# A change to a kernel

A Trainium2 kernel in raw Bass. Each change is traced through the code before it is run; then its result is given, and at the end why.

## The inputs

From the reference program:

~~~python
D_MODEL = 1024
BATCH = 1
SEQ = 1024
DEPTH = 1
DEC_BATCH = 8
DEC_SEQ = 8
PAST_LEN = 512
PAGE_SIZE = 128
HEAD_DIM = 64
N_MIXERS = 4
GROUP_W = D_MODEL // N_MIXERS
GROUP_HEADS = GROUP_W // HEAD_DIM
CHUNK = 128
Q_BLOCK = 128
CMP_LEN = 32
CMP_STRIDE = 16
CMP_HID = 128
SEL_LEN = 64
SEL_TOPK = 16
WINDOW = 512
CONV_W = 3
N_EXPERTS = 16
N_GROUPS = 4
EXP_PER_GROUP = N_EXPERTS // N_GROUPS
TOP_K = 2
D_EXPERT = D_MODEL // 4
FORGET_BIAS_INIT = 2.0
LN_EPS = 1e-5
SCALE = HEAD_DIM ** -0.5
NEG = -1e30
BIG = 1e30
DEEPNORM_ALPHA = (2 * DEPTH) ** 0.25
DEEPNORM_BETA = (8 * DEPTH) ** -0.25
SPLIT_SIZES = (GROUP_W, GROUP_W, GROUP_W, GROUP_W, GROUP_W, GROUP_HEADS, GROUP_W, 6 * HEAD_DIM, 3 * GROUP_HEADS, GROUP_W, GROUP_W, GROUP_W)
P_IN = sum(SPLIT_SIZES)
kernel_name = 'hybrid_gmlp_fox_nsa_conv_moe_step'
f32 = jnp.float32
~~~

The reference program's inputs, by name, type and shape:

~~~text
x_prompt: float32 [1, 1024, 1024]
x_sample: float32 [8, 8, 1024]
cache_fox_kv: float32 [1, 40, 128, 2, 4, 64]
cache_fox_logf: float32 [1, 40, 128, 4]
cache_nsa_kv: float32 [1, 40, 128, 4, 64]
state_nsa_win: float32 [1, 8, 512, 2, 64]
state_conv: float32 [1, 8, 2, 256]
page_table: int32 [8, 4]
w_in: float32 [1, 1024, 2704]
fox_b_f: float32 [1, 4]
gmlp_w_s: float32 [1, 4, 128, 128]
gmlp_b_s: float32 [1, 4, 128]
nsa_cmp_pe: float32 [1, 2, 32, 64]
nsa_cmp_w1: float32 [1, 2, 2048, 128]
nsa_cmp_w2: float32 [1, 2, 128, 64]
conv_w: float32 [1, 3, 256]
w_out: float32 [1, 1024, 1024]
ln_g: float32 [1, 2, 1024]
ln_b: float32 [1, 2, 1024]
w_router: float32 [1024, 16]
w_exp_gate: float32 [1, 16, 1024, 256]
w_exp_up: float32 [1, 16, 1024, 256]
w_exp_down: float32 [1, 16, 256, 1024]
~~~

## The kernel

This version passes the check below. Parts that the changes do not touch are left out, as marked.

~~~python
from contextlib import ExitStack
import concourse.bass as bass
from concourse import mybir
ALU = mybir.AluOpType
ACT = mybir.ActivationFunctionType
F32 = mybir.dt.float32
BF16 = mybir.dt.bfloat16
I32 = mybir.dt.int32
AX = mybir.AxisListType
P = 128
NEG = -1e30
LN_EPS = 1e-5
def build(nc, x_prompt, x_sample, cache_fox_kv, cache_fox_logf, cache_nsa_kv, state_nsa_win, state_conv,
# ... lines 14 to 17 left out
    SEQ, D = x_prompt.shape[1], x_prompt.shape[2]
# ... lines 19 to 21 left out
    KD = D // P
# ... lines 23 to 43 left out
    with ctx:
        def sb(name, shape, dt=F32):
            return ctx.enter_context(nc.sbuf_tensor(name, shape, dt))
        def sem(name):
            return ctx.enter_context(nc.semaphore(name))
        psum_all = ctx.enter_context(nc.psum_tensor("psum_all", [P, 8, 512], F32))
        psum = [psum_all[:, i, :] for i in range(8)]
        def banks(i, n):
            return psum_all[:, i:i + n, :].rearrange("p i n -> p (i n)")
        arena = sb("arena", [P, 46124])
        def at(off, *dims, part=P):
# ... lines 55 to 57 left out
            v = arena[0:part, off:off + n]
            names = " ".join(f"d{i}" for i in range(len(dims)))
            return v.rearrange(f"p ({names}) -> p {names}", **{f"d{i}": d for i, d in enumerate(dims)}) if len(dims) > 1 else v
        R_X = 0
        R_W = R_X + KD * TOK
# ... lines 63 to 65 left out
        R_UV = R_XR + 2 * D + 2 * 512
# ... lines 67 to 77 left out
        x_rows = at(R_XR, 2, D)
        xT = at(R_X, KD, TOK)
        w_buf = at(R_W, 2, KD * 512)
        uv = at(R_UV, TILES, 2 * GW)
        qk_rows = at(R_XR + 2 * D, 2, 2 * GW)
# ... lines 83 to 214 left out
        kcvc_T = at(R_X, 2, UNIT // 2, NU + 2)
# ... lines 216 to 225 left out
        fox_cache = at(R_X, 4 * NPG, 2 * GW)
# ... lines 227 to 241 left out
        o_m = at(R_NQ + D, 4, GW)
        o_nsa = at(R_NQ + D + 4 * GW, 2, DH)
        o_coef = at(R_NQ + D + 4 * GW + 2 * DH, 2, H)
# ... lines 245 to 297 left out
        ALPHA = 2 ** 0.25
        NE, F = w_router.shape[1], w_exp_gate.shape[3]
        EG = 4
        layer = at(R_W, TILES, D)
        R_WO = R_W + TILES * D
        wo = at(R_WO, KD, D)
        x1T = at(R_X, KD, TOK)
        x_res = at(R_NR, 2, D)
        mix_T = at(R_NR + 2 * D, 2, 2, P)
        ln_row = [at(R_NR + 2 * D + 4 * P, 2, D), at(R_WO + 2 * KD * F + F // P * D, 2, D)]
# ... lines 308 to 331 left out
        normed = sem("normed")
        x1_turned = sem("x1_turned")
        x1T_dve = sem("x1T_dve")
        x1T_act = sem("x1T_act")
        logits_done = sem("logits_done")
        rmax_ready = sem("rmax_ready")
        rexp_ready = sem("rexp_ready")
        TOP_K = 2
        MAX_SLOTS = (TOP_K * TOK + NE * (P - 1)) // P
        MIN_SLOTS = -(-TOP_K * TOK // P)
        NSL = MAX_SLOTS + 1
        x1_dram = nc.dram_tensor("x1_scratch", [TOK, D], F32, kind="Internal").ap()
        y_dram = nc.dram_tensor("slot_rows", [NSL, P, D], F32, kind="Internal").ap()
        slot_tok = sb("slot_tok", [P, NSL], I32)
        slot_gate = sb("slot_gate", [P, NSL])
        slot_of = sb("slot_of", [P, TOP_K * TILES], I32)
        T_UPTO, T_LAST = NSL, NSL + NE
        table = sb("table", [1, NSL + NE + 2], I32)
        free = [R_R1 + 3 * TILES + NE]
        def more(*dims):
            off = free[0]
            n = 1
            for d in dims:
                n *= d
            free[0] += n
            assert free[0] <= R_SK
            return at(off, *dims)
        no_rows = at(R_UV, D)
        no_rows_ready = sem("no_rows_ready")
        rest_cleared = sem("rest_cleared")
        lo_hot = at(R_UV, TOP_K * TILES, P)
        hot = more(TOP_K, TILES, NE)
        picked = more((TILES + 1) * NE // 2).bitcast(BF16).rearrange("p (t e) -> p t e", e=NE)
        ones_bf, tri_bf = more(P // 2).bitcast(BF16), more(P // 2).bitcast(BF16)
        pair_sums = more(TILES * EG, 6)
        le16 = more(NE, NE)
        le16_x = more(NE, NE)
        over = more(NE, TILES - 1)
        n_tiles, upto, alt16 = more(NE), more(NE), more(NE)
        pos16 = more(TILES, NE)
        pos_x = more(TOP_K * TILES, NE)
        pos, lo_pos, hi_cnt = [more(TOP_K * TILES) for _ in range(3)]
        ge_tile = more(TOP_K * TILES, NSL + 1)
        hi_hot = more(TOP_K * TILES, NSL)
        slot_vals = more(TOP_K * TILES, 2 * NSL)
        iota_f = more(P)
        iota_p = more(NSL + 1)
        tok_f = more(TILES)
        gate2 = more(TOP_K, TILES)
        e_cmp = more(NSL, NE - 1)[0:1]
        e_f = more(NSL + NE + 2)[0:1]
        N_EW = 3
        R_EW = [R_WO + i * KD * D for i in range(N_EW)]
        loads_of = [len(range(i, NE, N_EW)) for i in range(N_EW)]
        x_slot = at(R_X, D)
        xT_slot = at(R_X + 2 * D, KD, P)
# ... lines 388 to 393 stand in the diff
        EW_FIRST = [0, 16, 16]
        picked_ready = sem("picked_ready")
        ranked = sem("ranked")
        hots_ready = sem("hots_ready")
        slots_done = sem("slots_done")
        slots_ready = sem("slots_ready")
        x1_stored = sem("x1_stored")
        xs_in = sem("xs_in")
        tok_now = sb("tok_now", [P, 1], I32)
        tok_set = sem("tok_set")
        xs_turned = sem("xs_turned")
        xs_dve = sem("xs_dve")
        xs_act = sem("xs_act")
        hid_done = sem("hid_done")
        sil_ready = sem("sil_ready")
        h_ready = sem("h_ready")
        h_turned = sem("h_turned")
# ... lines 411 to 417 stand in the diff
        def last_tile(eng):
            return eng.value_load(table[0:1, T_LAST:T_LAST + 1], min_val=MIN_SLOTS - 1, max_val=MAX_SLOTS - 1)
        consts_ready = sem("consts_ready")
        x_loaded = [sem(f"x_loaded{i}") for i in range(2)]
        w_loaded = [sem(f"w_loaded{i}") for i in range(2)]
        w_half_loaded = sem("w_half_loaded")
        small_loaded = sem("small_loaded")
        turned = sem("turned")
        turn_copied = sem("turn_copied")
        proj_done = sem("proj_done")
        proj_copied = sem("proj_copied")
        dve_step = sem("dve_step")
        var_ready = sem("var_ready")
        lnv_ready = sem("lnv_ready")
        rstd_ready = sem("rstd_ready")
        v_ready = sem("v_ready")
        zg_done = sem("zg_done")
        zg_used = sem("zg_used")
        ws_turned = sem("ws_turned")
        ws_copied = sem("ws_copied")
        ws_masked = sem("ws_masked")
        z_used = sem("z_used")
        out_sem = sem("out_stored")
        outs_n = [0]
        GROUPS = [(A_U, 512), (B_Q, 512), (B_V, GW + H), (C_Q, GW), (C_KV, 6 * DH + 12)]
        LOADS = [[(c, w)] for c, w in GROUPS] + [[(D_H + f * P, P), (D_C + f * P, P), (D_B + f * P, P)]
                                                 for f in range(2)]
        NRG = len(GROUPS)
        N_ROWJ = NRG * TILES
        CHUNKS = [(0, 512), (512, 512), (SEQ, NS)]
        def w_view(g):
            n = sum(w for _, w in LOADS[g])
            return w_buf[:, g % 2, 0:KD * n].rearrange("p (k n) -> p k n", k=KD)
        def tok0(t):
            return t * P
        def halves(t, w):
            return [(0, 0, w)] if t < NT else [(0, 0, w // 2), (NS, w // 2, w - w // 2)]
        def w_last_use(g):
            return (g + 1) * TILES if g < NRG else N_ROWJ + 9 * (g - NRG + 1)
        k_stored = [sem(f"k_stored{i}") for i in range(2)]
        lf_past_in = sem("lf_past_in")
        def tail(sp):
            sp.wait_ge(k_stored[0], 16 * ((TILES + 1) // 2))
            sp.wait_ge(k_stored[1], 16 * (TILES // 2))
            sp.wait_ge(out_sem, 16 * outs_n[0])
            sp.wait_ge(conv_stored, 16 * 2 * (1 + NB))
        pool_step = sem("pool_step")
        ws_s_ready = sem("ws_s_ready")
        ws_loaded = sem("ws_loaded")
        def gate_rows(pe, t):
            n = rows_of[t]
            bank = psum[4 + t % 2]
            pe.wait_ge(v_ready, t + 1)
            if t == 0:
                pe.wait_ge(ws_masked, 1)
                pe.wait_ge(turn_copied, 2 * TILES - 1)
# ... lines 474 to 494 left out
        def copy_units(copy, src, u0):
            n = src.shape[-1] // UNIT
            for c in range(2):
                for odd in range(2):
                    ins = copy(kcvc_T[odd * DH:(odd + 1) * DH, c, :, u0:u0 + n],
                               src[c * DH:(c + 1) * DH, :].rearrange("p (u r o) -> p o r u", r=UNIT // 2, o=2)[:, odd])
            return ins
        def bank_units(copy, q):
            return copy_units(copy, psum[4 + q % 2], q * (512 // UNIT))
        def copy_keys(eng, copy, k):
# ... lines 505 to 508 left out
            return copy(KTs[0:rows, k % 4, :], psum[4 + k % 2][0:rows, :])
        act_step = sem("act_step")
        y_stored = sem("y_stored")
        def load_expert(sp, e, i):
            def src(w):
                return (w[0, e] if isinstance(e, int) else w[0, bass.ds(e, 1)].rearrange("o a b -> (o a) b")
# ... lines 515 to 518 left out
            sp.dma_start(at(R_EW[i] + KD * 2 * F, F // P, D), src(w_exp_down)).then_inc(ew_in[i], 16)
        block = ctx.enter_context(nc.Block())
        @block.sync
        def _(sp):
# ... lines 523 to 599 left out
            def load_pages(cache, dst, n, first, done):
                with sp.Fori(0, n // NPG) as i:
                    table = [sp.value_load(pages[0:1, bass.ds(i * NPG + (first + k), 1)], min_val=0, max_val=NPOOL - 1)
                             for k in range(NPG)]
                    for k, page in enumerate(table):
                        sp.dma_start(dst[:, bass.ds(i * NPG + k, 1), :], cache[bass.ds(page, 1)]).then_inc(done, 16)
# ... lines 606 to 667 left out
            sp.wait_ge(xs_in, 16)
            load_expert(sp, 2, 2)
            sp.wait_ge(no_rows_ready, 1)
            sp.wait_ge(down_done, 2)
            with sp.Fori(last_tile(sp) + 1, NSL) as t:
                sp.dma_start(y_dram[bass.ds(t, 1)].rearrange("s p d -> (s p) d"), no_rows[:]).then_inc(rest_cleared, 16)
            def next_expert(turn, i):
                done = sp.value_load(table[0:1, bass.ds(turn * N_EW + (T_UPTO + i), 1)], min_val=0, max_val=MAX_SLOTS)
                done, arrived = sp.to_reg(done + 1), sp.to_reg(turn * 48 + (48 + EW_FIRST[i]))
                sp.wait_ge(down_done, done)
                sp.wait_ge(ew_in[i], arrived)
                load_expert(sp, turn * N_EW + (N_EW + i), i)
            with sp.Fori(0, NE // N_EW - 1) as turn:
# ... lines 681 to 692 left out
        def _(pool):
# ... lines 694 to 714 left out
            pool.affine_select(out=causal_T[:], in_=zeros_bf[:], compare_op=ALU.is_ge, fill=NEG, base=0,
                               pattern=[[1, P]], channel_multiplier=-1).then_inc(split_consts, 1)
            pool.affine_select(out=far_T[:], in_=zeros_bf[:], compare_op=ALU.is_gt, fill=NEG, base=0,
                               pattern=[[-1, P]], channel_multiplier=1).then_inc(split_consts, 1)
            pool.memset(cmp_m[:], 0.0).then_inc(pool_step, 1)
            pool.memset(same[:], 1.0).then_inc(pool_step, 1)
            pool.memset(later[:], 1.0).then_inc(pool_step, 1)
            pool.memset(spread[:], 0.0).then_inc(pool_step, 1)
            pool.memset(lf_new[:], 1.0).then_inc(pool_step, 1)
            pool.wait_ge(pool_step, 9)
            pool.affine_select(out=cmp_m[:], in_=cmp_m[:], compare_op=ALU.is_ge, fill=NEG, base=1 - CMP_LEN,
                               pattern=[[P, NT], [-UNIT, NC_P]], channel_multiplier=1).then_inc(masks_ready, 1)
            pool.affine_select(out=any_cmp[:], in_=ones[:, 0:1], compare_op=ALU.is_ge, fill=0.0, base=1 - CMP_LEN,
                               pattern=[[0, 1]], channel_multiplier=1).then_inc(masks_ready, 1)
            pool.affine_select(out=later[:, PAST - P:PAST], in_=later[:, PAST - P:PAST], compare_op=ALU.is_gt, fill=0.0,
                               base=0, pattern=[[-1, P]], channel_multiplier=1).then_inc(masks_ready, 1)
            pool.affine_select(out=same[:], in_=same[:], compare_op=ALU.is_ge, fill=0.0, base=0,
                               pattern=[[-TN, NB], [-1, TN]], channel_multiplier=1).then_inc(masks_ready, 1)
            for g in range(2):
                base = -4 * TN * g
                pool.affine_select(out=spread[:, g, :], in_=spread[:, g, :], compare_op=ALU.not_equal, fill=1.0,
                                   base=base, pattern=[[-TN, 4], [0, H], [-1, TN]], channel_multiplier=1
                                   ).then_inc(masks_ready, 1)
                pool.affine_select(out=lf_new[:, g, :], in_=lf_new[:, g, :], compare_op=ALU.is_ge, fill=0.0,
                                   base=base, pattern=[[-TN, 4], [0, H], [0, TN]], channel_multiplier=1
                                   ).then_inc(masks_ready, 1)
            pool.wait_ge(masks_ready, 8)
            pool.affine_select(out=same[:], in_=same[:], compare_op=ALU.is_ge, fill=0.0, base=TN - 1,
                               pattern=[[TN, NB], [0, TN]], channel_multiplier=-1).then_inc(masks_ready, 1)
            for g in range(2):
                pool.affine_select(out=lf_new[:, g, :], in_=lf_new[:, g, :], compare_op=ALU.is_ge, fill=0.0,
                                   base=4 * TN * g, pattern=[[TN, 4], [0, H], [1, TN]], channel_multiplier=-1
                                   ).then_inc(masks_ready, 1)
            pool.iota(iota_i[:], pattern=[[1, P]], base=0, channel_multiplier=0).then_inc(masks_ready, 1)
            pool.iota(tok_i[:], pattern=[[P, TILES]], base=0, channel_multiplier=1).then_inc(masks_ready, 1)
            pool.wait_ge(ws_copied, 1)
            pool.affine_select(out=ws_T[:], in_=ws_T[:], compare_op=ALU.is_ge, fill=0.0, base=0,
                               pattern=[[0, H], [1, P]], channel_multiplier=-1).then_inc(ws_masked, 1)
            pool.memset(ws_s[:], 0.0).then_inc(pool_step, 1)
            pool.wait_ge(pool_step, 10)
            pool.wait_ge(ws_masked, 1)
            for b in range(NB):
                pool.dma_start(ws_s[TN * b:TN * b + TN, :, TN * b:TN * b + TN], ws_T[0:TN, :, 0:TN]
                               ).then_inc(ws_s_ready, 16)
            pool.wait_ge(z_used, 12)
            pool.wait_ge(conv_stored, 16 * 2 * (1 + NB))
            pool.memset(nsa_shift, 0.0).then_inc(rows_cleared, 1)
            def gather_x1(col, n):
                pool.tensor_copy(tok_now[:], slot_tok[:, col]).then_inc(tok_set, 1)
                pool.wait_ge(x1_stored, 16 * TILES)
                pool.wait_ge(tok_set, n)
                pool.indirect_dma_start(x_slot[:], None, x1_dram,
                                        bass.IndirectOffsetOnAxis(ap=tok_now[:], axis=0)).then_inc(xs_in, 16)
            pool.wait_ge(slots_ready, 1)
            gather_x1(slice(0, 1), 1)
            last = last_tile(pool)
            rest = pool.value_load(table[0:1, T_LAST + 1:T_LAST + 2], min_val=1, max_val=NSL - MIN_SLOTS)
# ... lines 772 to 777 stand in the diff
            for i in range(N_EW):
                pool.wait_ge(ew_in[i], 48 * loads_of[i] + EW_FIRST[i])
            pool.wait_ge(ys_stored, stored)
            pool.wait_ge(rest_cleared, cleared)
            rows = y_dram.rearrange("s p d -> (s p) d")
            for t in range(TILES):
                n = rows_of[t]
                for k in range(TOP_K):
                    c = k * TILES + t
                    pool.indirect_dma_start(y_pair[0:n, t, k, :], None, rows,
                                            bass.IndirectOffsetOnAxis(ap=slot_of[0:n, c:c + 1], axis=0)
                                            ).then_inc(yp_in[t], 16)
            for t in range(1, TILES, 2):
                n = rows_of[t]
                v = layer[0:n, t, :]
                pool.wait_ge(gained, t + 1)
                pool.tensor_tensor(v, v, ln_row[1][0:n, 1, :], ALU.add).then_inc(odd_normed, 1)
        @block.scalar
        def _(act):
            act.dma_start(ws_rows, gmlp_w_s[0].rearrange("h t s -> t h s")).then_inc(ws_loaded, 16)
            act.dma_start(bs[:, 0, :], gmlp_b_s[0].rearrange("h t -> t h"),
                          allow_slow_non_contiguous=True).then_inc(small_loaded, 16)
            for b in range(NB):
                act.dma_start(bs[TN * b:TN * b + TN, 1, :], gmlp_b_s[0, :, 0:TN].rearrange("h t -> t h"),
                              allow_slow_non_contiguous=True).then_inc(small_loaded, 16)
            act.dma_start(bias_f[:], fox_b_f[0].partition_broadcast(P)).then_inc(small_loaded, 16)
            for f in range(2):
                act.dma_start(cw[:, f, :], conv_w[0, :, f * P:(f + 1) * P].rearrange("j p -> p j"),
                              allow_slow_non_contiguous=True).then_inc(small_loaded, 16)
            for f in range(2):
                for b in range(NB):
                    act.dma_start(z_s[:, f, b, 0:2], state_conv[0, b, :, f * P:(f + 1) * P].rearrange("j p -> p j"),
                                  allow_slow_non_contiguous=True).then_inc(small_loaded, 16)
            for t in range(TILES):
                act.wait_ge(proj_done, t + 1)
                n = rows_of[t]
                for p0, c0, cn in halves(t, 2 * GW):
                    ins = nc.scalar.activation(uv[0:n, t, c0:c0 + cn], psum[t % 4][p0:p0 + n, 0:cn], ACT.Gelu_apprx_tanh)
                ins.then_inc(proj_copied, 1)
            act.wait_ge(var_ready, TILES + 1)
            nc.scalar.activation(ln_stat[:, :, :, 1], ln_stat[:, :, :, 1], ACT.Ln, bias=lnc[:, 0:1]).then_inc(lnv_ready, 1)
            act.wait_ge(lnv_ready, 1)
            nc.scalar.activation(ln_stat[:, :, :, 1], ln_stat[:, :, :, 1], ACT.Exp, scale=-0.5).then_inc(rstd_ready, 1)
            j = TILES
            for g in range(1, NRG):
                for t in range(TILES):
                    n, w = rows_of[t], GROUPS[g][1]
                    act.wait_ge(proj_done, j + 1)
                    if g == 1 and t >= 2:
                        act.wait_ge(turned, TILES + t - 1)
                        act.wait_ge(k_stored[t % 2], 16 * (t // 2))
                    if g == 1 and t < 2:
                        act.wait_ge(ws_turned, 1)
                    if g == 3:
                        act.wait_ge(turned, 2 * TILES + max(t - 1, 0))
                        if t < 2:
# ... lines 834 to 843 left out
                    if g == 3 and t < NT:
                        nc.scalar.copy(qk_rows[:, t % 2, :].rearrange("p (h b d) -> p h b d", h=H, b=2),
                                       ps[:, 0:GW].rearrange("p (h d) -> p h d", h=H).unsqueeze(2).to_broadcast([P, H, 2, DH])
                                       ).then_inc(proj_copied, 1)
                    else:
                        for p0, c0, cn in halves(t, w):
                            rows = min(cn, out.shape[-1] - c0)
                            ins = nc.scalar.copy(out[:, c0:c0 + rows], ps[p0:p0 + n, 0:rows])
                            if rows < cn:
                                ins = nc.scalar.copy(b_f[0:n, :, t], ps[p0:p0 + n, rows:cn])
# ... lines 854 to 865 left out
            for f in range(2):
                if f:
                    act.wait_ge(z_used, 3)
                for c, (c0, cn) in enumerate(CHUNKS):
                    act.wait_ge(proj_done, N_ROWJ + 9 * f + c + 1)
                    nc.scalar.copy(dh_T[c], psum[(N_ROWJ + 9 * f + c) % 4][:, 0:cn]).then_inc(proj_copied, 1)
# ... lines 872 to 877 left out
            def sum_exps(i):
                (k0, k1), n = stat_keys(i)
                act.wait_ge(st_max, i + 1)
                for x, (first, col) in enumerate(zip((k0, k1), stat_cols(i))):
                    S = banks(4 * (i % 2) + 2 * x, 2)[:, first * P:n * P]
# ... lines 883 to 892 left out
            def exp_work(u):
# ... lines 894 to 906 left out
                else:
                    w = 1024 if with_win(u) else 512
                    nc.scalar.activation(PW[:, u % 4].rearrange("p b n -> p (b n)")[:, 0:w],
                                         banks(2 * (u % 3), 2)[:, 0:w], ACT.Exp).then_inc(w_exp, 1)
            for u in range(N_WK):
                exp_work(u)
            for q in range(1, 2 + NB, 2):
                act.wait_ge(cc_turned, q + 1)
                bank_units(nc.scalar.copy, q).then_inc(cc_act, 1)
            act.wait_ge(comp_done, 2)
            act.wait_ge(conv_stored, 16 * 2 * (1 + NB))
            for c in range(2):
                ins = nc.scalar.copy(hid_bias[:, c:c + 1], psum[c][:, NU:NU + 1])
# ... lines 920 to 923 left out
                                     bias=hid_bias[:, c:c + 1]).then_inc(hid_ready, 1)
            act.wait_ge(cmp_proj, 1)
            nc.scalar.copy(cmpT_k[:, 0:NCB], psum[2][0:DH, 0:NCB])
            nc.scalar.copy(cmp_v_p[0:NC_P, :], psum[3][0:NC_P, 0:DH])
            nc.scalar.copy(cmp_v_s[0:NC_S], psum[4][0:NC_S, 0:NB * DH].rearrange("p (b d) -> p b d", b=NB)
                           ).then_inc(cmp_kv, 1)
            for qt in range(NT + 1):
                if qt < NT:
                    act.wait_ge(c_shifted, qt + 1)
                    v = P_buf[:, qt % 2, 0:H * NC_P]
                    nc.scalar.activation(v, v, ACT.Exp).then_inc(c_exp, 1)
                if qt >= 1:
                    act.wait_ge(c_turned, qt)
                    if qt >= 3:
                        act.wait_ge(c_out, qt - 2)
                    nc.scalar.copy(PT_buf[0:NC_P, (qt - 1) % 2, 0:512], psum[4 + (qt - 1) % 2][0:NC_P, :]
                                   ).then_inc(c_pt, 1)
            k = 0
            for u, (br, g) in enumerate(sjobs):
                while k < len(units) and units[k][0] == u:
                    if k % 2:
                        copy_keys(act, nc.scalar.copy, k).then_inc(kt_act, 1)
                    k += 1
                act.wait_ge(smax_ready, u + 1)
                if u >= 2:
                    act.wait_ge(sp_turned, u - 1)
                    act.wait_ge(so_done, u - 1)
                w = NC_S if br == "cmp" else SW
                nc.scalar.activation(Ps[:, u % 2, 0:w], banks(2 * (u % 2), 2)[:, 0:w], ACT.Exp,
                                     bias=s_stat[:, u % 2, 0:1], accum_out=s_stat[:, u % 2, 1:2]).then_inc(sp_ready, 1)
            steps = [1]
            def link(ins):
                steps[0] += 1
                ins.then_inc(act_step, 1)
                act.wait_ge(act_step, steps[0])
            def deviation(i, t):
                n, m = rows_of[t], TILES * i + t
                st = ln2_s[0:n, t, :] if i else ln_s[0:n, t % 2, :]
                act.wait_ge(mean_ready, m + 1)
                link(nc.scalar.activation(banks(2 * (m % 2), 2)[0:n, :], layer[0:n, t, :], ACT.Square, bias=st[:, 1:2],
                                          accum_out=st[:, 2:3]))
                nc.scalar.activation(st[:, 2:3], st[:, 2:3], ACT.Sqrt, bias=lnc[0:n, 0:1], scale=1.0 / D).then_inc(std_ready, 1)
            def after_turn(t):
                n = rows_of[t]
                act.wait_ge(x1_turned, t + 1)
                nc.scalar.copy(x1T[:, 0:4, tok0(t):tok0(t) + n],
                               psum[6][:].rearrange("p (k n) -> p k n", k=4)[:, :, 0:n]).then_inc(x1T_act, 1)
            act.wait_ge(ys_ready, 1)
            for t in range(TILES + 1):
                if t < TILES:
                    deviation(0, t)
                if t >= 1:
                    after_turn(t - 1)
            act.wait_ge(rmax_ready, 1)
            pv = probs[:].rearrange("p t e -> p (t e)")
            nc.scalar.activation(pv, pv, ACT.Exp).then_inc(rexp_ready, 1)
# ... lines 980 to 1001 stand in the diff
                    store_rows(t)
# ... lines 1003 to 1013 stand in the diff
                v = layer[0:n, t, :]
                act.wait_ge(scale_ready, t + 1)
                nc.scalar.activation(v, v, ACT.Identity, scale=ln2_s[0:n, t, 3:4], bias=ln2_s[0:n, t, 0:1]).then_inc(scaled, 1)
            for t in range(TILES + 1):
                if t < TILES:
                    deviation(1, t)
                if t >= 1:
                    scale(t - 1)
        @block.tensor
        def _(pe):
            def turn_x(t):
                n = rows_of[t]
                pe.wait_ge(x_loaded[t % 2], 16 * (t // 2 + 1))
                if t >= 2:
                    pe.wait_ge(turn_copied, t - 1)
                for k in range(KD):
                    ins = nc.tensor.transpose(psum[4 + 2 * (t % 2) + k // 4][:, (k % 4) * P:(k % 4) * P + n],
                                              x_rows[0:n, t % 2, k * P:(k + 1) * P], ident[0:n, 0:n])
                ins.then_inc(turned, 1)
            def project_rows(g, t):
                j = g * TILES + t
                n, w = rows_of[t], GROUPS[g][1]
                if (g, t) == (0, 0):
                    pe.wait_ge(w_half_loaded, 16)
                elif t == 0:
                    pe.wait_ge(w_loaded[g % 2], w_count(g))
                if g == 0:
                    pe.wait_ge(turn_copied, t + 1)
                if j >= 4:
                    pe.wait_ge(proj_copied, j - 3)
                wv = w_view(g)
                for k in range(KD):
                    if (g, t, k) == (0, 0, KD // 2):
                        pe.wait_ge(w_loaded[0], w_count(0))
                    for p0, c0, cn in halves(t, w):
                        ins = nc.tensor.matmul(psum[j % 4][p0:p0 + n, 0:cn], xT[:, k, tok0(t):tok0(t) + n],
                                               wv[:, k, c0:c0 + cn], start=(k == 0), stop=(k == KD - 1),
                                               tile_position=(0, p0) if t == NT else None, skip_group_check=(t == NT))
                ins.then_inc(proj_done, 1)
            def turn_rows(g, t):
                e = {1: 1, 3: 2, 4: 3}[g] * TILES + t
                n = rows_of[t]
                pe.wait_ge(proj_copied, g * TILES + t + 1)
                pe.wait_ge(turn_copied, e - 1)
                if e == 2 * TILES:
                    pe.wait_ge(zg_used, TILES)
                A, B = psum[4 + 2 * (e % 2)], psum[5 + 2 * (e % 2)]
                I = ident[0:n, 0:n]
                if g == 1:
                    for pair in range(2):
                        for bank, c in ((A, 0), (B, GW)):
                            ins = nc.tensor.transpose(bank[:, pair * P:pair * P + n],
                                                      qk_rows[0:n, t % 2, c + pair * P:c + (pair + 1) * P], I)
                elif g == 3:
                    for h in range(H):
                        q = qk_rows[0:n, t % 2, h * DH:(h + 1) * DH]
# ... lines 1070 to 1124 left out
            def stat_scores(i):
# ... lines 1126 to 1136 left out
                S = [banks(4 * (i % 2) + 2 * p, 2) for p in range(2)]
# ... lines 1138 to 1159 left out
            def work_scores(u):
# ... lines 1161 to 1169 left out
                some = range(2 if kind == "fox" or with_win(u) else 1)
                q0 = max(kt * P, c * 512)
                cn = (c + 1) * 512 - q0 if kind == "fox" else 512
                for p in some:
# ... lines 1174 to 1181 left out
                for p in some:
# ... lines 1183 to 1188 left out
            def work_out(u):
# ... lines 1190 to 1197 left out
                last = kt == last_key(u)
                if kind == "fox":
                    q0 = max(kt * P, c * 512)
                    for p in range(2):
                        v = fox_v[:, kt, (2 * hp + p) * DH:(2 * hp + p + 1) * DH]
                        ins = nc.tensor.matmul(O[half(p), q0 - c * 512:512], v, PW[:, u % 4, p, 0:(c + 1) * 512 - q0],
                                               start=(kt == 0), stop=last, skip_group_check=True, tile_position=(0, DH * p))
                else:
                    brs = range(2 if with_win(u) else 1)
                    for b in brs:
                        v = nsa_rows[:, kt, (3 + 2 * b) * DH:(4 + 2 * b) * DH]
                        ph = PW[:, u % 4, b, :].rearrange("k (i p q) -> k p i q", i=2, p=2)
                        for p in range(2):
                            ins = nc.tensor.matmul(O[half(p), 0:2 * P].rearrange("d (i q) -> d i q", i=2), v, ph[:, p],
                                                   start=(kt == 0 and b == 0), stop=(last and b == brs[-1]),
# ... lines 1213 to 1518 left out
            for j in range(TOP_K * TILES):
                ins = nc.tensor.matmul(psum[6][:, 0:2 * NSL], lo_hot[:, j, :], slot_vals[:, j, :],
                                       start=(j == 0), stop=(j == TOP_K * TILES - 1))
                if j == 0:
                    ins.then_inc(down_done, 1)
            ins.then_inc(slots_done, 1)
            def turn_slots(n_in):
                pe.wait_ge(xs_in, n_in)
                for k in range(KD):
                    ins = nc.tensor.transpose(psum[4 + k // 4][:, (k % 4) * P:(k % 4 + 1) * P],
                                              x_slot[:, k * P:(k + 1) * P], ident[:])
                    if k % 4 == 3:
                        ins.then_inc(xs_turned, 1)
            def weights_of(t):
                e = pe.value_load(table[0:1, bass.ds(t, 1)], min_val=0, max_val=NE - 1)
                return (e % N_EW) * (R_EW[1] - R_EW[0]) + R_EW[0], e
            def down(w_at, n):
                pe.wait_ge(hT_ready, n)
                if not isinstance(n, int) or n > 1:
                    pe.wait_ge(y_dve, n - 1)
                for half in range(2):
                    for f in range(F // P):
                        ins = nc.tensor.matmul(psum[2 + half][:], h_T[:, f, :],
                                               arena[:, bass.ds(w_at + (KD * 2 * F + f * D + half * 512), 512)],
                                               start=(f == 0), stop=(f == F // P - 1))
                ins.then_inc(down_done, 1)
            def slot_tile(t):
                w_at, e = weights_of(t)
                for i in range(N_EW):
                    pe.wait_ge(ew_in[i], ((e + (N_EW - i)) // N_EW) * 48 + EW_FIRST[i])
                pe.wait_ge(xs_dve, t + 1)
                pe.wait_ge(xs_act, t + 1)
                for k in range(KD):
                    ins = nc.tensor.matmul(psum[0][:], xT_slot[:, k, :], arena[:, bass.ds(w_at + k * 2 * F, 2 * F)],
                                           start=(k == 0), stop=(k == KD - 1))
                ins.then_inc(hid_done, 1)
                turn_slots(t * 16 + 32)
                if not isinstance(t, int) or t > 0:
                    down(weights_of(t - 1)[0], t)
                pe.wait_ge(h_ready, t + 1)
                for f in range(F // P):
                    ins = nc.tensor.transpose(psum[6][:, f * P:(f + 1) * P], h_row[:, f * P:(f + 1) * P], ident[:])
                ins.then_inc(h_turned, 1)
            pe.wait_ge(slots_ready, 1)
            last = last_tile(pe)
            turn_slots(16)
            slot_tile(0)
            with pe.Fori(1, last + 1) as t:
                slot_tile(t)
            down(weights_of(last)[0], last + 1)
        @block.vector
        def _(dve):
            steps = [0]
            def link(ins):
                steps[0] += 1
                ins.then_inc(dve_step, 1)
                dve.wait_ge(dve_step, steps[0])
# ... lines 1576 to 1945 left out
            for u, (br, g) in enumerate(sjobs):
# ... lines 1947 to 1960 left out
                nc.vector.tensor_reduce(s_stat[:, u % 2, 0:1], banks(2 * (u % 2), 2)[:, 0:w], AX.X, ALU.max, negate=True
# ... lines 1962 to 1970 left out
            def add_residual(t):
# ... lines 1972 to 1977 left out
                if t < NT:
                    link(nc.vector.scalar_tensor_tensor(out=layer[0:n, t, :], in0=x_res[0:n, t % 2, :], scalar=ALPHA,
                                                        in1=banks(2 * (t % 2), 2)[0:n, :], op0=ALU.mult, op1=ALU.add,
                                                        accum_out=st[:, 0:1]))
                else:
                    for i in range(2):
                        cols = slice(i * 512, (i + 1) * 512)
                        link(nc.vector.scalar_tensor_tensor(out=layer[0:n, t, cols], in0=x_res[0:n, t % 2, cols],
                                                            scalar=ALPHA, in1=psum[2 * (t % 2) + i][NS * i:NS * i + n, :],
                                                            op0=ALU.mult, op1=ALU.add, accum_out=st[:, i:i + 1]))
                    link(nc.vector.tensor_tensor(st[:, 0:1], st[:, 0:1], st[:, 1:2], ALU.add))
                nc.vector.tensor_scalar(st[:, 1:2], st[:, 0:1], -1.0 / D, None, ALU.mult).then_inc(mean_ready, 1)
# ... lines 1990 to 2073 left out
                    link(V.scalar_tensor_tensor(out=pm[:], in0=hot[:, 0], scalar=-4.0, in1=pm[:], op0=ALU.mult, op1=ALU.add))
            link(V.memset(hot[NS:P, :, NT, :], 0.0))
            V.tensor_tensor(picked[:, 0:TILES, :], hot[:, 0], hot[:, 1], ALU.add).then_inc(picked_ready, 1)
            link(V.tensor_tensor(r1[2][:], r1[0][:], r1[1][:], ALU.add))
            link(V.reciprocal(r1[2][:], r1[2][:]))
            link(V.tensor_tensor(gate2[:, 0], r1[0][:], r1[2][:], ALU.mult))
            link(V.tensor_tensor(gate2[:, 1], r1[1][:], r1[2][:], ALU.mult))
            CH2 = TOP_K * TILES
            dve.wait_ge(ranked, 1)
            counts = psum[5][:, TILES * NE:(TILES + 1) * NE]
            ranks = psum[5][:, 0:TILES * NE].rearrange("p (t e) -> p t e", e=NE)
            link(V.tensor_tensor(over[:], counts.unsqueeze(2).to_broadcast([P, NE, TILES - 1]),
                                 iota_p[:, 1:TILES].unsqueeze(1).to_broadcast([P, NE, TILES - 1]), ALU.is_gt))
            link(V.tensor_reduce(n_tiles[:], over[:], AX.X, ALU.add))
            link(V.tensor_scalar(n_tiles[:], n_tiles[:], 1.0, None, ALU.add))
            link(V.tensor_tensor(le16_x[:], le16[:], n_tiles[:].unsqueeze(1).to_broadcast([P, NE, NE]), ALU.mult))
            link(V.tensor_reduce(upto[:], le16_x[:], AX.X, ALU.add))
            link(V.tensor_tensor(n_tiles[:], upto[:], n_tiles[:], ALU.subtract))
            link(V.scalar_tensor_tensor(out=pos16[:], in0=n_tiles[:].unsqueeze(1).to_broadcast(full), scalar=float(P),
                                        in1=ranks, op0=ALU.mult, op1=ALU.add))
            link(V.tensor_tensor(pos_x[:].rearrange("p (k t) e -> p k t e", k=TOP_K), hot[:],
                                 pos16[:].unsqueeze(1).to_broadcast([P, TOP_K, TILES, NE]), ALU.mult))
            link(V.tensor_reduce(pos[:], pos_x[:], AX.X, ALU.add))
            link(V.tensor_tensor(ge_tile[:], pos[:].unsqueeze(2).to_broadcast([P, CH2, NSL + 1]),
                                 iota_p[:].unsqueeze(1).to_broadcast([P, CH2, NSL + 1]), ALU.is_gt))
            link(V.tensor_reduce(hi_cnt[:], ge_tile[:], AX.X, ALU.add))
            link(V.scalar_tensor_tensor(out=lo_pos[:], in0=hi_cnt[:], scalar=-float(P), in1=pos[:],
                                        op0=ALU.mult, op1=ALU.add))
            link(V.tensor_scalar(lo_pos[:], lo_pos[:], float(P - 1), None, ALU.add))
            link(V.tensor_tensor(lo_hot[:], lo_pos[:].unsqueeze(2).to_broadcast([P, CH2, P]),
                                 iota_f[:].unsqueeze(1).to_broadcast([P, CH2, P]), ALU.is_equal))
            link(V.tensor_tensor(hi_hot[:], ge_tile[:, :, 0:NSL], ge_tile[:, :, 1:NSL + 1], ALU.subtract))
            for k in range(TOP_K):
                kt = slice(k * TILES, (k + 1) * TILES)
                V.tensor_tensor(slot_vals[:, kt, 0:NSL], hi_hot[:, kt, :],
                                tok_f[:].unsqueeze(2).to_broadcast([P, TILES, NSL]), ALU.mult)
                ins = V.tensor_tensor(slot_vals[:, kt, NSL:2 * NSL], hi_hot[:, kt, :],
                                      gate2[:, k].unsqueeze(2).to_broadcast([P, TILES, NSL]), ALU.mult)
            ins.then_inc(hots_ready, 1)
            link(V.tensor_scalar(pos[:], pos[:], -1.0, None, ALU.add))
            link(V.tensor_copy(slot_of[:], pos[:]))
            link(V.tensor_tensor(e_cmp[:], upto[0:1, 0:NE - 1].unsqueeze(1).to_broadcast([1, NSL, NE - 1]),
                                 iota_f[0:1, 0:NSL].unsqueeze(2).to_broadcast([1, NSL, NE - 1]), ALU.is_le))
            link(V.tensor_reduce(e_f[:, 0:NSL], e_cmp[:], AX.X, ALU.add))
            link(V.tensor_copy(e_f[:, T_UPTO:T_UPTO + NE], upto[0:1, :]))
            for i, (a, b) in enumerate(((1.0, -1.0), (-1.0, float(NSL)))):
                link(V.tensor_scalar(e_f[:, T_LAST + i:T_LAST + i + 1], upto[0:1, NE - 1:NE], a, b, ALU.mult, ALU.add))
            link(V.tensor_copy(table[:], e_f[:]))
            dve.wait_ge(slots_done, 1)
            link(V.tensor_copy(slot_gate[:], psum[6][:, NSL:2 * NSL]))
            V.tensor_copy(slot_tok[:], psum[6][:, 0:NSL]).then_inc(slots_ready, 1)
            dve.wait_ge(slots_ready, 1)
            def copy_x(n_turned):
                dve.wait_ge(xs_turned, n_turned)
                V.tensor_copy(xT_slot[:, 0:4, :], psum[4][:].rearrange("p (k n) -> p k n", k=4)).then_inc(xs_dve, 1)
            def copy_rows(n, before):
# ... lines 2130 to 2137 stand in the diff
                copy_x(t * 2 + 3)
# ... lines 2139 to 2144 stand in the diff
            with dve.Fori(1, last) as before:
                slot_tile(before + 1, before)
            copy_rows(last + 1, last * 16)
            def add_rows(t):
                n = rows_of[t]
                st, v = ln2_s[0:n, t, :], layer[0:n, t, :]
# ... lines 2151 to 2159 stand in the diff
                st = ln2_s[0:rows_of[t], t, :]
                dve.wait_ge(std_ready, TILES + t + 1)
                dve.wait_ge(mean_ready, TILES + t + 1)
                link(V.reciprocal(st[:, 3:4], st[:, 2:3]))
                V.tensor_tensor(st[:, 0:1], st[:, 1:2], st[:, 3:4], ALU.mult).then_inc(scale_ready, 1)
            def gain(t):
                n = rows_of[t]
                v = layer[0:n, t, :]
                dve.wait_ge(scaled, t + 1)
                if t == 0:
                    dve.wait_ge(ln_in, 32)
                V.tensor_tensor(v, v, ln_row[1][0:n, 0, :], ALU.mult).then_inc(gained, 1)
                if t % 2 == 0:
                    dve.wait_ge(gained, t + 1)
                    V.tensor_tensor(v, v, ln_row[1][0:n, 1, :], ALU.add).then_inc(normed, 1)
            for t in range(TILES + 2):
                if t < TILES:
                    add_rows(t)
                if 1 <= t <= TILES:
                    scales(t - 1)
                if t >= 2:
                    gain(t - 2)
_INS = ['x_prompt', 'x_sample', 'cache_fox_kv', 'cache_fox_logf', 'cache_nsa_kv', 'state_nsa_win', 'state_conv',
        'page_table', 'w_in', 'fox_b_f', 'gmlp_w_s', 'gmlp_b_s', 'nsa_cmp_pe', 'nsa_cmp_w1', 'nsa_cmp_w2', 'conv_w',
        'w_out', 'ln_g', 'ln_b', 'w_router', 'w_exp_gate', 'w_exp_up', 'w_exp_down']
_OUTS = [(1, 1024, 1024), (8, 8, 1024), (1, 1, 1024, 2, 4, 64), (1, 8, 8, 2, 4, 64), (1, 1, 1024, 4), (1, 8, 8, 4),
         (1, 1, 1024, 4, 64), (1, 8, 8, 4, 64), (1, 1, 512, 2, 64), (1, 8, 512, 2, 64), (1, 1, 2, 256), (1, 8, 2, 256),
         (1, 8, 8, 4, 64)]
def kernel(**inputs):
    import numpy as np
    import concourse.bacc as bacc
    from concourse.bass_utils import run_bass_kernel_spmd as run
    nc = bacc.Bacc("TRN2", target_bir_lowering=False, num_devices=1)
    arrays, args = {}, []
    for name in _INS:
        a = np.ascontiguousarray(inputs[name])
        arrays[f"in_{name}"] = a
        args.append(nc.dram_tensor(f"in_{name}", a.shape, mybir.dt.from_np(a.dtype), kind="ExternalInput").ap())
    for i, shape in enumerate(_OUTS):
        args.append(nc.dram_tensor(f"out_{i}", shape, F32, kind="ExternalOutput").ap())
    build(nc, *args)
    r = run(nc, [arrays], core_ids=[0])
    return tuple(r.results[0][f"out_{i}"] for i in range(len(_OUTS)))
~~~

## The check

Each version is built for the chip and then run in the instruction-level simulator with its race detector on. The run must end, and the outputs must be finite and agree with the reference within bounds. A version can fail by a data race, a semaphore race, a deadlock, NaN or inf, wrong values, a read of memory that it has not written, or a refusal by the build. The simulator fills memory that was never written with NaN and refuses most reads of bytes that still belong to an earlier tile. The race detector takes semaphore waits and drains, with what follows from them, as order. Queue order serves between TensorE's matmuls and transposes, except in the row-tile case below; on another engine it does not order a compute instruction's write after an earlier compute instruction's read, whatever the distance. It also counts as data races, when nothing orders them, two engines on one PSUM bank and 32-partition quadrant, reads included; two matmuls from different row tiles of one tiling mode into one bank and quadrant; and two Pool instructions in which different Q7 cores both read or both write the same 16 partitions, the cores being counted from each operand's start partition. A wait on an engine's compute instruction covers its earlier compute instructions. Most reads of SBUF or PSUM bytes last written under another tensor's name are refused, padding included.

## Change 1, to the kernel above

~~~diff
--- before.py
+++ after.py
@@ -388,6 +388,10 @@
         y_slot = at(R_X + 4 * D, D)
         sil = at(R_X + 6 * D, F)
         h_row = at(R_X + 6 * D + F, F)
+        N_XG = 3
+        xg_ready = sem("xg_ready")
+        def x_gated(t):
+            return arena[:, bass.ds((t % N_XG) * (2 * D) + (R_X + D), D)]
         h_T = at(R_X + 6 * D + 2 * F, F // P, P)
         y_pair = at(R_EW[1], TILES, TOP_K, D)
         ew_in = [sem(f"ew_in{i}") for i in range(N_EW)]
@@ -411,7 +415,6 @@
         hT_ready = sem("hT_ready")
         down_done = sem("down_done")
         y_dve = sem("y_dve")
-        y_act = sem("y_act")
         ys_stored = sem("ys_stored")
         yp_in = [sem(f"yp_in{i}") for i in range(TILES)]
         odd_normed = sem("odd_normed")
@@ -772,6 +775,7 @@
             pool.memset(no_rows[:], 0.0).then_inc(no_rows_ready, 1)
             with pool.Fori(0, last + 1) as t:
                 pool.wait_ge(xs_turned, t * 2 + 2)
+                pool.wait_ge(xg_ready, t + 1)
                 gather_x1(bass.ds(t + 1, 1), pool.to_reg(t + 2))
             pool.wait_ge(xs_in, last * 16 + 32)
             stored, cleared = pool.to_reg(last * 16 + 16), pool.to_reg(rest * 16)
@@ -980,22 +984,14 @@
             def copy_x(n_turned):
                 act.wait_ge(xs_turned, n_turned)
                 nc.scalar.copy(xT_slot[:, 4:8, :], psum[5][:].rearrange("p (k n) -> p k n", k=4)).then_inc(xs_act, 1)
-            def copy_rows(n, before):
-                if not isinstance(before, int) or before > 0:
-                    act.wait_ge(ys_stored, before)
-                act.wait_ge(down_done, n + 1)
-                nc.scalar.copy(y_slot[:, 512:1024], psum[3][:]).then_inc(y_act, 1)
             def store_rows(n):
-                act.wait_ge(y_act, n)
                 act.wait_ge(y_dve, n)
                 act.dma_start(y_dram[bass.ds(n - 1, 1)].rearrange("s p d -> (s p) d"), y_slot[:]).then_inc(ys_stored, 16)
-            def slot_tile(t, before):
+            def slot_tile(t):
                 some = not isinstance(t, int) or t > 0
                 act.wait_ge(hid_done, t + 1)
                 nc.scalar.activation(sil[:], psum[0][:, 0:F], ACT.Silu).then_inc(sil_ready, 1)
                 copy_x(t * 2 + 4)
-                if some:
-                    copy_rows(t, before * 16)
                 act.wait_ge(h_turned, t + 1)
                 nc.scalar.copy(h_T[:].rearrange("p f n -> p (f n)"), psum[6][:, 0:F]).then_inc(hT_ready, 1)
                 if some:
@@ -1003,11 +999,9 @@
             act.wait_ge(slots_ready, 1)
             last = last_tile(act)
             copy_x(2)
-            slot_tile(0, -1)
-            slot_tile(1, 0)
-            with act.Fori(1, last) as before:
-                slot_tile(before + 1, before)
-            copy_rows(last + 1, last * 16)
+            slot_tile(0)
+            with act.Fori(1, last + 1) as t:
+                slot_tile(t)
             store_rows(last + 1)
             def scale(t):
                 n = rows_of[t]
@@ -2130,8 +2124,15 @@
                 if not isinstance(before, int) or before > 0:
                     dve.wait_ge(ys_stored, before)
                 dve.wait_ge(down_done, n + 1)
-                V.tensor_copy(y_slot[:, 0:512], psum[2][:]).then_inc(y_dve, 1)
+                V.tensor_tensor(y_slot[:], banks(2, 2), x_gated(n - 1), ALU.add).then_inc(y_dve, 1)
+            def gate_x1(t):
+                dve.wait_ge(xs_in, t * 16 + 16)
+                V.tensor_scalar(x_gated(t), x_slot[:], slot_gate[:, bass.ds(t, 1)], ALPHA, ALU.mult, ALU.mult
+                                ).then_inc(xg_ready, 1)
             def slot_tile(t, before):
+                if not isinstance(before, int):
+                    dve.wait_ge(y_dve, before)
+                gate_x1(t + 1)
                 dve.wait_ge(sil_ready, t + 1)
                 V.scalar_tensor_tensor(out=h_row[:], in0=psum[0][:, F:2 * F], scalar=slot_gate[:, bass.ds(t, 1)],
                                        in1=sil[:], op0=ALU.mult, op1=ALU.mult).then_inc(h_ready, 1)
@@ -2139,6 +2140,7 @@
                 if not isinstance(t, int) or t > 0:
                     copy_rows(t, before * 16)
             last = last_tile(dve)
+            gate_x1(0)
             copy_x(1)
             slot_tile(0, -1)
             slot_tile(1, 0)
@@ -2151,9 +2153,7 @@
                 dve.wait_ge(yp_in[t], 16 * TOP_K)
                 if t == 0:
                     dve.wait_ge(x1_stored, 16 * TILES)
-                link(V.scalar_tensor_tensor(out=v, in0=v, scalar=ALPHA, in1=y_pair[0:n, t, 0, :],
-                                            op0=ALU.mult, op1=ALU.add))
-                link(V.scalar_tensor_tensor(out=v, in0=v, scalar=1.0, in1=y_pair[0:n, t, 1, :],
+                link(V.scalar_tensor_tensor(out=v, in0=y_pair[0:n, t, 0, :], scalar=1.0, in1=y_pair[0:n, t, 1, :],
                                             op0=ALU.mult, op1=ALU.add, accum_out=st[:, 0:1]))
                 V.tensor_scalar(st[:, 1:2], st[:, 0:1], -1.0 / D, None, ALU.mult).then_inc(mean_ready, 1)
             def scales(t):
~~~

### Trace

1. Hunks in order.
- Names: adds `N_XG = 3`, `xg_ready` and `x_gated(t)`, which is `arena` at `R_X + D + (t % 3) * 2D`, width D.
- Semaphores: drops `y_act`.
- Pool: `pool.wait_ge(xg_ready, t + 1)` before each later gather into `x_slot`.
- ACT: loses `copy_rows` (psum[3] into the right half of `y_slot`) and its waits on `ys_stored` and `down_done`; `store_rows` waits on `y_dve` only; the loop becomes `slot_tile(0)` plus `Fori(1, last + 1)`.
- DVE: `copy_rows` adds banks 2 and 3 to `x_gated(n - 1)` over all of `y_slot`; new `gate_x1`; a `y_dve` wait in `slot_tile`; `gate_x1(0)` at the start.
- `add_rows`: one add of the two `y_pair` rows, without `ALPHA * v`.

2. Space. With D = 1024, `x_slot` covers R_X+0..D, `xT_slot` 2D..3D (8*128), `y_slot` 4D..5D, and `sil`, `h_row`, `h_T` run from 6D to 6D+768. `x_gated` takes D..2D, 3D..4D and 5D..6D. These are the gaps, and R_X holds KD*TOK = 8*1088 = 8704 columns. No overlap. The bytes earlier held `x1T`, whose logit reads on PE precede the slot matmuls; DVE passes `dve.wait_ge(slots_ready, 1)`, behind `slots_done`, before `gate_x1(0)`.

3. Operands. `V.tensor_scalar(x_gated(t), x_slot[:], slot_gate[:, bass.ds(t, 1)], ALPHA, ...)` has one SBUF tensor, one fp32 pointer scalar and one immediate. The add takes `banks(2, 2)`, [128, 1024], as its only PSUM input and an SBUF second input. The Trainium skill's PSUM page allows at most one PSUM tensor input on VectorE, which holds here. Every operand starts at partition 0, so no quadrants differ. The modulo on a loop value inside an `arena` slice is also what `weights_of` builds on PE.

4. Index bounds. MAX_SLOTS = (2176 + 2032)//128 = 32 and NSL = 33. The largest `last` is 31, so `gate_x1` goes to last+1 = 32, inside `slot_gate`'s 33 columns. MIN_SLOTS is 17, so `last` is at least 16 and the loops have trips.

5. Gather counts. Gathers are 0 (before the loop) and t+1 for t = 0..last, hence last+2 of them. DVE gates 0, then 1 and 2 in the two static tiles, then before+2 for before = 1..last-1, which is 3..last+1: also last+2. Pool trip t needs gate t, and the highest is `last`; met. Can `xs_in >= 16(t+1)` be met by a mix of gathers? Gather t+1 is issued only after `xs_turned >= 2t+2`, and PE turned slot t after its own full `xs_in` wait. At most one gather is in flight.

6. Overwriting `x_slot`: gather t+1 follows PE's second turn increment and DVE's `xg_ready >= t+1`, so both readers are finished.

7. Same-engine read after write: does `copy_rows(n)` see a finished `x_gated(n-1)`? The skill's Vector page says the drain does not make this safe without a semaphore. No direct wait on `xg_ready` exists in DVE. The path is indirect: gate n-1 raises `xg_ready` to n, Pool trip n-1 waits for it and issues gather n, and `gate_x1(n)` on DVE waits `xs_in >= 16n+16`. For n = 1, `gate_x1(1)` runs in `slot_tile(0)`, ahead of `copy_rows(1)` in `slot_tile(1)`. For the final n = last+1, `gate_x1(last+1)` ran in `slot_tile(last)`. The chain closes at both ends.

8. Buffer reuse. `gate_x1(3)` in the trip before = 1 rewrites buffer 0, last read by `copy_rows(1)`, and `dve.wait_ge(y_dve, 1)` stands just ahead. A middle trip, before = 7: gate 9 rewrites gate 6's buffer, read by `copy_rows(7)`; `y_dve >= 7` covers it. The static tiles write buffers 1 and 2 for the first time, so skipping the wait for integers is harmless.

9. The removed ACT waits. Bank 3 was evacuated by ACT; now the reader is DVE, and `down` waits `y_dve >= n-1` before rewriting banks 2 and 3. `down_done` starts with one from the slot matmul, so down n gives n+1, as `dve.wait_ge(down_done, n + 1)` asks. The right half of `y_slot` is now written after DVE's `ys_stored` wait: n = 2 waits 16, the last waits 16*last. `store_rows(n)` waits `y_dve >= n`, which covers the single full-width write. After the loop ACT's `deviation(1, 0)` has m = 9 and writes banks 2 and 3; `store_rows(last + 1)` waited for the last DVE read of them, so no bank conflict.

10. Deadlock by hand. PE turns slot 0 and raises `xs_turned` to 2; DVE gates 0; Pool gathers 1. DVE copies its half of `xT_slot`, ACT the other, then PE does hid 0. DVE's `gate_x1(1)` needs only gather 1, so `sil_ready` and `h_row` follow. PE turns slot 1, giving `xs_turned` 4; `xg_ready` is 2, so gather 2 goes out. In `slot_tile(1)` DVE waits for gather 2, which needs nothing later on DVE. PE's `down` 1 needs `hT_ready >= 1`, given by ACT in `slot_tile(0)`. Then h 1, `copy_x(5)` and `copy_rows(1)` with `down_done >= 2`.
In general trip t, DVE's gate t+1 needs PE's turn of slot t, made in PE's tile t-1, and gate t, from DVE's previous tile. ACT's `store_rows(t)` waits for `copy_rows(t)`, which needs store t-1 from ACT's previous tile. Every edge points backward. The last gather (last+1) is issued on the turn of slot `last`, and PE's final `turn_slots` takes it.

11. Other buffers on the shortened ACT path: `h_T` is rewritten after `h_turned >= t+1`, which follows `down` of t-1 in PE order. PE's next psum[6] transposes follow `hT_ready >= t`. `sil` is rewritten after a later hid, itself behind `h_ready`. None relied on ACT's `down_done`.

12. Values. `h_row` is already multiplied by `slot_gate`, so the slot row becomes g*y + ALPHA*g*x1. `gate2` is r1 over the sum, so the two gates add to 1 and a token's two rows sum to ALPHA*x1 plus the expert mix. Unfilled positions have token 0 and gate 0 from the one-hot matmul, hence finite zeros. Difference from the old form is fp32 rounding.
`x1_dram` against `layer`: the storing lines are left out, but the experts already take their input from that scratch as x1.

13. `add_rows` now writes `layer` without reading it; the `x1_stored` wait at t = 0 still precedes the write, `yp_in[t]` precedes the reads, and `link` precedes the use of `st[:, 0:1]`. Nothing else wrote `v` meanwhile.

14. Weighing: no fault was found. The riskiest new access is DVE's read of `x_gated(n - 1)`, which has no direct semaphore wait; `dve.wait_ge(xs_in, t * 16 + 16)`, behind Pool's `xg_ready` wait, closes it. What remains is doubt about how the builder takes two register offsets in one DVE instruction. The forecast is a pass.

Verdict before the run: it passes the check (chance of passing: 85 in 100).

### Result

The version passed the check. It also gave the right result on a Trainium2 chip.

## Why change 1 passed

A near version failed with a data race:

~~~text
RaceCondition: Single-core race (core 0)
WRITE(arena) without proper synchronization with prior op READ(arena) which is DVE instruction #727, but this WRITE is only synchronized with DVE instructions through #724.
Prior Instruction I-6547 : DVE TensorTensor wait:S[down_done]>=2 out=[dt.float32@arena_set+4096:[[46124, 128], [1, 1024]]] in=[dt.float32@psum_all_set+1024:[[4096, 128], [1, 1024]], dt.float32@arena_set+1024:[[46124, 128], [1, 1024]]] op=AluOpType.add  update:S[y_dve]++1
[cut]
~~~

From that version to this one:

~~~diff
--- before.py
+++ after.py
@@ -2131,4 +2131,6 @@
                                 ).then_inc(xg_ready, 1)
             def slot_tile(t, before):
+                if not isinstance(before, int):
+                    dve.wait_ge(y_dve, before)
                 gate_x1(t + 1)
                 dve.wait_ge(sil_ready, t + 1)
~~~

`x_gated` rotates through three buffers, so the gate written for slot 3 returns to slot 0's. In the first loop trip (`before` = 1), `gate_x1(3)` writes `arena` at R_X + D, which `copy_rows(1)` read one tile earlier on the same engine.

The near version lacked `dve.wait_ge(y_dve, before)`. Its message names the prior read: the add waiting for `down_done` >= 2, reading `arena_set+1024` and writing `arena_set+4096`, which is `copy_rows(1)`. The write is not named; it is likely `gate_x1(3)`.

The remaining chain explains the gap. `gate_x1(3)` waits for gather 3, which waits for `xg_ready` >= 3. Slot 2's gate raises that count in `slot_tile(1)`, before `copy_rows(1)`. DVE is thus covered through #724, likely that gate, and not through #727.

In the passing version `y_dve` >= 1 is the completion of `copy_rows(1)`, and `before` keeps pace on later trips. The rule comes from the stated check and the message: outside TensorE, queue order does not order a compute instruction's write after an earlier compute instruction's read. The Trainium skill's Vector page measures only read-after-write. The near version on a chip: not run.

The trace in hindsight. The forecast was right. Step 8 decided it: it took gate 3 back to buffer 0 and closed the reuse with `dve.wait_ge(y_dve, 1)`, the line whose absence failed the near version. Step 14 ranked a different access, the read of `x_gated(n - 1)`, as riskiest.

Step 3 is false in "The modulo on a loop value inside an `arena` slice is also what `weights_of` builds": there `e` comes from `pe.value_load`, so the modulo is on a table value. The pass settles step 14's doubt about register offsets.

Steps 2 (logit reads) and 12 (the store of x1) rested partly on left-out lines. The other counts hold: 32 slots at most, NSL 33, last+2 gathers and gates.

To carry over. When a change adds a rotating buffer that one engine both fills and reads, take the first write that returns to a buffer and find a wait covering its last read. A count raised before that read, like `xg_ready` here, does not cover it in this check.
